# A change to a kernel

A Trainium2 kernel in raw Bass. Each change is traced through the code before it is run; then its result is given, and at the end why.

## The inputs

From the reference program:

~~~python
D_MODEL = 1024
BATCH = 1
SEQ = 256
DEPTH = 2
GRID_W = 64
CTX_LEN = 256
HEAD_DIM = 64
BRANCH_W = 512
N_BRANCH = 3
A_HEADS = 8
A_KV_HEADS = 2
A_GROUP = A_HEADS // A_KV_HEADS
WINDOW = 128
A_KV_W = A_KV_HEADS * HEAD_DIM
CONV_K = 3
NA_HEADS = 8
NA_ROWS_MAX = 8
NA_COLS = 16
ROPE_BASE = 10000.0
IN_SIZES = (BRANCH_W, A_KV_W, A_KV_W, BRANCH_W, BRANCH_W, BRANCH_W, BRANCH_W, BRANCH_W, BRANCH_W, N_BRANCH * D_MODEL)
IN_COLS = sum(IN_SIZES)
FFN_DENSE = 2816
N_EXPERTS = 8
TOP_K = 2
FFN_EXPERT = 3584
MOE_BLOCK = 128
N_DENSE = (DEPTH + 1) // 2
N_MOE = DEPTH // 2
RMS_EPS = 1e-6
kernel_name = "hybrid_gated_window_conv_natten_moe_dit"
_drawn_inputs = setup_inputs
def setup_inputs(seed: int = 0) -> dict:
    key = jax.random.key(seed)
    ks = jax.random.split(key, 24)
    D = D_MODEL
    def nrm(k, shape, s):
        return jax.random.normal(k, shape, jnp.float32) * s
    return {
        "x": nrm(ks[0], (BATCH, SEQ, D), 1.0),
        "c": nrm(ks[1], (BATCH, D), 1.0),
        "ctx": nrm(ks[2], (BATCH, CTX_LEN, D), 1.0),
        "c_ctx": nrm(ks[3], (D,), 1.0),
        "w_ada": nrm(ks[4], (DEPTH, D, 6 * D), 0.5 * D ** -0.5),
        "b_ada": nrm(ks[5], (DEPTH, 6 * D), 0.02),
        "g_pre_mix": 1.0 + nrm(ks[6], (DEPTH, D), 0.02),
        "g_post_mix": 1.0 + nrm(ks[7], (DEPTH, D), 0.02),
        "g_pre_ffn": 1.0 + nrm(ks[8], (DEPTH, D), 0.02),
        "g_post_ffn": 1.0 + nrm(ks[9], (DEPTH, D), 0.02),
        "w_in": nrm(ks[10], (DEPTH, D, IN_COLS), D ** -0.5),
        "b_gate": nrm(ks[11], (DEPTH, N_BRANCH * D), 0.02),
        "sink": nrm(ks[12], (DEPTH, A_HEADS), 0.5),
        "conv_w": nrm(ks[13], (DEPTH, CONV_K, BRANCH_W), CONV_K ** -0.5),
        "rpb": nrm(ks[14], (DEPTH, NA_HEADS, 2 * NA_ROWS_MAX - 1, 2 * NA_COLS - 1), 0.1),
        "w_branch": nrm(ks[15], (DEPTH, N_BRANCH, BRANCH_W, D), BRANCH_W ** -0.5),
        "w_out": nrm(ks[16], (DEPTH, D, D), D ** -0.5),
        "w_gu_dense": nrm(ks[17], (N_DENSE, D, 2 * FFN_DENSE), D ** -0.5),
        "w_dn_dense": nrm(ks[18], (N_DENSE, FFN_DENSE, D), FFN_DENSE ** -0.5),
        "w_router": nrm(ks[19], (N_MOE, D, N_EXPERTS), D ** -0.5),
        "b_router": nrm(ks[20], (N_MOE, N_EXPERTS), 0.01),
        "w_gu_moe": nrm(ks[21], (N_MOE, N_EXPERTS, D, 2 * FFN_EXPERT), D ** -0.5),
        "w_dn_moe": nrm(ks[22], (N_MOE, N_EXPERTS, FFN_EXPERT, D), FFN_EXPERT ** -0.5),
    }
def setup_inputs(seed=0):
    import zlib
    import numpy as np
    out = dict(_drawn_inputs(seed))
    spreads = {}
    factors = {'g_post_mix': 2.933,
     'g_post_ffn': 6.484,
     'b_gate': 3.424,
     'sink': 8.0,
     'rpb': 8.0,
     'b_router': 3.46}
    for name, (base, spread) in spreads.items():
        noise = np.random.default_rng([zlib.crc32(name.encode()), seed]).standard_normal(out[name].shape)
        drawn = base * np.exp(spread * noise) if base else spread * noise
        out[name] = __import__('jax').numpy.asarray(drawn.astype(out[name].dtype))
    for name, factor in factors.items():
        out[name] = (out[name] * factor).astype(out[name].dtype)
    return out
~~~

## The kernel

This version passes the check below. Parts that the changes do not touch are left out, as marked.

~~~python
import numpy as np
import concourse.bass as bass
from concourse import mybir
from contextlib import ExitStack
F32 = mybir.dt.float32
F32R = mybir.dt.float32r
I32 = mybir.dt.int32
ALU = mybir.AluOpType
ACT = mybir.ActivationFunctionType
AX = mybir.AxisListType
P = 128
D = 1024
KT = D // P
SEQ = 256
TOK = 512
# ... lines 16 to 36 left out
RAW_E = 14
# ... lines 38 to 42 left out
V_ALL = 124
def mixer_plan(ada):
    slabs, steps = [], []
# ... lines 46 to 97 left out
ADA_FIRST = 8
ADA_STOP = 11
ADA_MIXER = [(0, s) for s in range(ADA_FIRST, ADA_SLABS)] + [(1, s) for s in range(ADA_SLABS - 2 * ADA_STOP)]
ADA_ORDER = [s for i in range(ADA_FIRST // 2) for s in (i, ADA_FIRST // 2 + i)]
# ... lines 102 to 111 left out
def build_program(nc, a, out):
    ctx = ExitStack()
    with ctx:
        def sb(name, shape, dt=F32):
            return ctx.enter_context(nc.sbuf_tensor(name, shape, dt))
        def sem(name):
            return ctx.enter_context(nc.semaphore(name))
# ... lines 119 to 124 left out
        slabs = sb("slabs", [P, RAW_E, 2048])
        slab_e = [slabs[:, n, :] for n in [4, 5, 6, 7, 8, 9, 10, 11, 12, 13, 0, 1, 2, 3]]
        xm = sb("xm", [P, 2, KT, SEQ])
        M = sb("M", [P, 14336])
        def view(t, at, *shape):
            n = int(np.prod(shape))
            v = t[:, at:at + n]
            if len(shape) == 2:
                v = v.rearrange("p (a b) -> p a b", b=shape[1])
            if len(shape) == 3:
                v = v.rearrange("p (a b c) -> p a b c", b=shape[1], c=shape[2])
            return v
# ... lines 137 to 149 left out
        bias = view(M, 9216, 2, 2, 256)
        hf2 = view(M, 9216, 2, TOK)
        pr = view(M, 10240, 2, TOK)
        sq = view(M, 10240, 2, TOK)
        c_pad = view(M, 12288, KT, 62)
# ... lines 155 to 161 stand in the diff
        stop_buf = [ada_m + [slabs[:, n, :] for n in (4, 5, 0, 1, 2, 3)] + ada_m + [slabs[:, 4, :]],
                    ada_m + [slabs[:, n, :] for n in (6, 7, 8, 9, 0, 1, 2, 3)] + [ada_m[0]]]
        def ada_rows(n):
            return (adr_a if n < ADA_BESIDE_A else adr_c)[:, n % 2, :]
        prT = view(M, 11264, 2, 4, P)
        rs = view(M, 11264, TOK)
        sd = view(M, 11776, TOK)
        dg = view(M, 11776, 4, P)
        gt = view(M, 12800, 2, TOK)
        gt3 = view(M, 12800, 3, TOK)
        tmp = view(M, 13824, TOK)
        hfa = view(M, 0, KT, SEQ)
        xt = view(M, 0, D)
        ht = view(M, 2048, 2, D)
# ... lines 176 to 188 left out
        ident = sb("ident", [P, P])
# ... lines 190 to 195 left out
        mean = sb("mean", [P, P])
        sel = sb("sel", [P, 32])
        eps = sb("eps", [P, 1])
        root = sb("root", [P, 2, 4])
        tab = sb("tab", [1, 1])
        vec = sb("vec", [P, 2, V_ALL])
        cc = sb("cc", [P, KT, 2])
# ... lines 203 to 211 left out
        posi = sb("posi", [P, 4], I32)
        xs = nc.dram_tensor("moe_rows", (MAX_JOBS + 1, CAP, D), F32).ap()
        ys = nc.dram_tensor("moe_out", (MAX_JOBS, TG, 32, D), F32).ap()
        pp = [ctx.enter_context(nc.psum_tensor(f"pp{i}", [P, 512], F32)) for i in range(2)]
# ... lines 216 to 223 stand in the diff
        stop_rows = sem("stop_rows")
# ... lines 225 to 232 stand in the diff
        sq_added = sem("sq_added")
        dg_done, cast_done = sem("dg_done"), sem("cast_done")
        scaled, affine, h_split = sem("scaled"), sem("affine"), sem("h_split")
        x_upd = sem("x_upd")
        ob_split, m_split = sem("ob_split"), sem("m_split")
        scores_done, pre_done, exp_done = sem("scores_done"), sem("pre_done"), sem("exp_done")
        probs_done, pT_done, pT_copied, pv_done = sem("probs_done"), sem("pT_done"), sem("pT_copied"), sem("pv_done")
        o_hi, o_split = sem("o_hi"), sem("o_split")
        bias_in, bias_ready = [sem("bias_in0"), sem("bias_in1")], sem("bias_ready")
        silu_done, gu_taken, hF_done = sem("silu_done"), sem("gu_taken"), sem("hF_done")
        act_self, dve_self, pool_self = sem("act_self"), sem("dve_self"), sem("pool_self")
        rt_pe, rt_act, rt_dve, routed, ht_copied = sem("rt_pe"), sem("rt_act"), sem("rt_dve"), sem("routed"), sem("ht_copied")
        zeroed, zero_out, pos_ready, xs_in, x_full, y_out = (sem(n) for n in ("zeroed", "zero_out", "pos_ready", "xs_in", "x_full", "y_out"))
        rows_back = [[sem(f"rows_back{c}{n}") for n in range(2)] for c in range(2)]
        ys_ready = sem("ys_ready")
        f_y, f_tok, f_sq, f_sum, f_sd, f_diag, f_t = (sem(n) for n in ("f_y", "f_tok", "f_sq", "f_sum", "f_sd", "f_diag", "f_t"))
        y_bank = [S + T, pp + O]
        half_gath = sem("half_gath")
        og_ready, og_T, og_copied = sem("og_ready"), sem("og_T"), sem("og_copied")
        e_raw = [sem(f"e_raw{i}") for i in range(RAW_E)]
        e_used, e_onehot, e_gath, e_xg = sem("e_used"), sem("e_onehot"), sem("e_gath"), sem("e_xg")
        e_silu, e_h, e_T, e_hT = sem("e_silu"), sem("e_h"), sem("e_T"), sem("e_hT")
        e_yb = sem("e_yb")
        out_done = sem("out_done")
# ... lines 257 to 259 left out
        nmain, nbr = ADA_FIRST, 0
# ... lines 261 to 303 left out
        def plan_mixer(l):
# ... lines 305 to 307 left out
            rows = []
# ... lines 309 to 314 left out
            for slots, (what, i, u) in flow:
# ... lines 316 to 325 left out
                rows.append(dict(slots=slots, scale=rows[-1]["slots"] if rows else [], what=what, i=i, u=gu, g=ga, t=t, bank=bank,
                                 use=use[bank], l=l))
                bank = 1 - bank
            assert len(rows) % 2 == 0
            mixer_steps[l] = rows
        t = ADA_FIRST
# ... lines 332 to 346 left out
                use[b] += DN_STAGE // 2
        plan_stop(1)
        plan_mixer(1)
        T_DENSE, USE_DENSE = t, list(use)
        step_of = {(l, r["what"], r["i"]): r for l in range(2) for r in mixer_steps[l]}
        ada_mix = [step_of[0, "ada", i]["g"] for i in ADA_MIXER]
        ada_src = {}
        filled = [32] * 4
        def place(g, buf, j, after):
            filled[j] += 16
            ada_src[g] = (buf, j, filled[j], after)
        for n, g in enumerate(ada_mix):
            if n < ADA_BESIDE_A:
                place(g, ada_a[n % 2], n % 2, ada_use[ada_mix[n - 2]] if n >= 2 else ADA_FIRST + 2)
# ... lines 361 to 385 left out
            def link(self, ins):
                self.eng.wait_ge(self.s, self.mark(ins))
        def loop(eng, n, body, own=None, first=False):
            k0 = 0
            if first:
# ... lines 391 to 404 left out
                own.base, own.k = start + (n - 1 - k0) * per[0], 0
            body(n - 1, True)
        block = ctx.enter_context(nc.Block())
# ... lines 408 to 415 stand in the diff
                    buf, j, _, after = ada_src[g]
                    sp.wait_ge(tile_done, after)
                    sp.dma_start(buf, src[arr][idx, :, :]).then_inc(ada_full[j], 16)
                    return
                n = ring_of[g]
                if n >= 2:
# ... lines 422 to 439 stand in the diff
            sp.dma_start(cmask[:], a["cmask"]).then_inc(consts_in, 16)
            sp.dma_start(wr[:], a["w_router"]).then_inc(consts_in, 16)
            sp.dma_start(br[:], a["b_router"]).then_inc(consts_in, 16)
            def load_stop(b, n, after):
                sp.wait_ge(tile_done, after)
                sp.dma_start(stop_buf[b][n], a["w_main"][stop_main[b] + n, :, :]).then_inc(stop_full[n], 16)
# ... lines 446 to 462 left out
            def expert_slab(e, i, r):
                sp.dma_start(slab_e[i % RAW_E], a["w_moe"][bass.ds(e * JOB_SLABS + r, 1), :, :]
                             .rearrange("a p n -> (a p) n")).then_inc(e_raw[i % RAW_E], 16)
            sp.wait_ge(tile_done, step_of[1, "br", (2, KT - 1)]["t"])
            for i in range(6):
                expert_slab(0, i, i)
            sp.wait_ge(tile_done, T_DENSE)
            for i in range(6, RAW_E):
                expert_slab(0, i, i)
            sp.wait_ge(routed, 1)
            last = sp.value_load(jobs[0:1, N_LIST + 1:N_LIST + 2], min_val=MIN_JOBS - 1, max_val=MAX_JOBS - 1)
            def rows_of(j):
                sp.dma_start(xt[0:CAP, :], xs[bass.ds(j, 1), :, :].rearrange("a p n -> (a p) n")).then_inc(x_full, 16)
            for i in range(RAW_E, JOB_SLABS, 2):
                sp.wait_ge(e_used, i + 1)
                expert_slab(0, i, i)
                if i == 2 * RAW_E - 2:
                    sp.wait_ge(xs_in, 16 * 4)
                    rows_of(1)
            def job(j, more):
                e = sp.value_load(jobs[0:1, bass.ds(j, 1)], min_val=0, max_val=NE - 1)
                for i in range(0, JOB_SLABS, 2):
                    sp.wait_ge(e_used, j * JOB_SLABS + (i + 1))
                    expert_slab(e, i, i)
                    if i == 12 and more:
                        sp.wait_ge(e_gath, j + 1)
# ... lines 489 to 492 left out
            for k in (0, KT // 2):
                sp.wait_ge(x_upd, 8 * 3 + k + KT // 2)
                sp.dma_start(out[:, k:k + KT // 2, :], xm[:, 0, k:k + KT // 2, :]).then_inc(out_done, 16)
            sp.wait_ge(out_done, 32)
        @block.gpsimd
        def _(pool):
            own = Own(pool, pool_self)
            pool.memset(eps[:], EPS).then_inc(eps_ready, 1)
            pool.memset(mean[:], 1.0 / D).then_inc(eps_ready, 1)
# ... lines 502 to 516 left out
            pool.wait_ge(tile_done, t_gu[0] + 4)
# ... lines 518 to 540 left out
        def _(act):
            own = Own(act, act_self)
            nxt = [0]
            def split_hi(slot, rslot, half, w, gval, tdep):
                if half == 0:
                    act.wait_ge(raw_full[rslot], gval)
                if tdep is not None:
                    act.wait_ge(tile_done, tdep)
                act.activation(wsp[:, slot, 0, 0:w], raw[:, rslot, half * w:half * w + w], ACT.Copy
                               ).then_inc(hi_done, 1)
            def split_to(u, row=None):
                while nxt[0] <= u and nxt[0] < N_UNITS and (row is None or ready(nxt[0], row)):
                    n = nxt[0]
                    split_hi(n % 4, n // 2 % 2, n % 2, width[n], 16 * (n // 4 + 1), last_use[n - 4] if n >= 4 else None)
                    nxt[0] += 1
            def stage_ahead(u0, t0, w, i, s, last):
                if last and s == 1:
                    split_to(nxt[0] + 1)
# ... lines 559 to 564 left out
                    nxt[0] += 2
            def use_table(func):
                act.activation(tab[:], eps[0:1, :], func)
            act.wait_ge(vec_in, 32)
# ... lines 569 to 578 stand in the diff
                elif n:
                    act.wait_ge(sum_done, 8 * n + k - 1)
                elif k >= 4:
                    act.wait_ge(sum_done, k - 3)
                dst = sq[:, k % 2, 0:N] if n else sq4[:, k % 4, 0:N]
                if len(src.shape) == 3:
                    dst = dst.rearrange("p (a b) -> p a b", b=SEQ)
                act.activation(dst, src, ACT.Square).then_inc(sq_done, 1)
            def start():
# ... lines 588 to 609 stand in the diff
                act.wait_ge(scaled, 8 * (n // 2) + k + 1)
                for s in range(N // SEQ):
                    c = slice(SEQ * s, SEQ * s + SEQ)
                    dst = hfa[:, k, :] if n == 6 else hx[:, 0, k, c]
                    act.activation(dst, gt[:, k % 2, c], ACT.Identity, bias=mod[:, l, 3 * which, k, s:s + 1]
                                   ).then_inc(affine, 1)
            def prenorm(n, l, which, N, hcount):
                for k in range(KT):
                    act.wait_ge(x_upd, 8 * hcount[0] + k + 1)
                    square(xm[:, :, k, :] if N == TOK else xm[:, 0, k, :], n, k, N)
                norm_root(n, N)
                if n < 6:
                    act.wait_ge(tile_done, t_stop[n // 4] + ADA_STOP)
                    act.activation(adr_f[:, 0, :], O[0][:, 0:256], ACT.Copy).then_inc(stop_rows, 1)
# ... lines 624 to 627 left out
            def load_bias(l, head):
                act.dma_start(bias[:, head % 2, :, :], a["rpb_rows"][l, head]).then_inc(bias_in[head % 2], 16)
            def attn(l, b, s):
                units = attn_units(l)
                nqt = (TOK if l == 0 else SEQ) // P
                for half in range(2):
                    n = 2 * (s - 1) + half
                    if 0 <= n < len(units):
# ... lines 636 to 640 left out
                        act.activation(prT[:, half, 0:kts, :], T[half][:, 0:kts * P].rearrange("p (a b) -> p a b", b=P),
                                       ACT.Copy).then_inc(pT_copied, 1)
                for half in range(2):
                    n = 2 * s + half
                    if n < len(units):
                        tt, qt, _ = units[n]
                        w = unit_base[l, b] + n
                        N = TOK if qt < 2 else SEQ
# ... lines 649 to 659 left out
                if 0 <= 2 * (s - 3) < len(units) and units[2 * (s - 3)][1] == nqt - 1:
# ... lines 661 to 663 left out
                    act.activation(o_br[2 * b][:, 0, tt, 0:nqt * P], O[ot % 2][:, 0:nqt * P], ACT.Copy).then_inc(o_hi, 1)
            def mixer(l, nn, hcount):
                nq = TOK if l == 0 else SEQ
                for row in mixer_steps[l]:
# ... lines 668 to 673 left out
                    def take(dst, s=None, scale=1.0, func=ACT.Copy, **kw):
                        act.wait_ge(tile_done, row["t"])
                        act.activation(dst, s if s is not None else src[:, 0:nq], func, scale=scale, **kw
                                       ).then_inc(taken[bank], 1)
                    if what == "ada":
                        n = ADA_MIXER.index(i)
                        if n >= 2:
                            act.wait_ge(tile_done, step_of[l, "ada_t", ADA_MIXER[n - 2]]["t"])
# ... lines 682 to 715 left out
                    elif what == "wout":
                        act.wait_ge(tile_done, row["t"])
                        if i == 0:
                            use_table(ACT.Sqrt)
                        if i == 0 and l == 0:
                            act.wait_ge(m_split, 8)
                            act.dma_start(xm[:], a["x_both"]).then_inc(x_back, 16)
# ... lines 723 to 727 left out
            def ffn():
                for h in range(2):
# ... lines 730 to 733 left out
                    def body(i, last):
                        for s in range(2):
                            stage_ahead(u0, t0, 1024, i, s, last)
                            act.wait_ge(tile_done, t0 + 4 * i + 2 * s + 1)
                            act.activation(gt[:, s, :], S[s][:, :], ACT.Silu).then_inc(silu_done, 1)
# ... lines 739 to 742 left out
                    if h == 0:
# ... lines 744 to 746 left out
                        def body(i, last):
                            for s in range(2):
                                stage_ahead(u0, t0, w, i, s, last)
                                act.wait_ge(tile_done, t0 + 4 * i + 2 * s + 2)
# ... lines 751 to 769 left out
            act.dma_start(ctab[:], a["routing"]).then_inc(rc_in, 16)
# ... lines 771 to 791 left out
            def channels(j, first=False, more=True):
# ... lines 793 to 795 left out
                for u in range(JOB_SLABS if more else JOB_SLABS - RAW_E):
# ... lines 797 to 809 left out
                    act.activation(tge[:, q % 2, 2, :], T[q % 2][:, 0:P], ACT.Silu).then_inc(e_silu, 1)
                    if not more and q == 1:
                        act.wait_ge(y_out, j * 64 + 64)
                        act.activation(tab[:], eps[0:1, :], ACT.Copy).then_inc(ys_ready, 1)
# ... lines 814 to 818 left out
            def job(j, first=False):
# ... lines 820 to 822 left out
                act.activation(yb[:, 0:2, :], O[0][:, :].rearrange("p (a b) -> p a b", b=256), ACT.Copy).then_inc(e_yb, 1)
                act.activation(yb[:, 2, :], O[1][:, 0:256], ACT.Copy).then_inc(e_yb, 1)
# ... lines 825 to 834 left out
            act.activation(yb[:, 0:2, :], O[0][:, :].rearrange("p (a b) -> p a b", b=256), ACT.Copy).then_inc(e_yb, 1)
# ... lines 836 to 840 left out
            for n in range(2):
                act.wait_ge(f_sum, n + 1)
                act.activation(rt[:, 178 + n:179 + n], rt[:, 204 + n:205 + n], ACT.Sqrt, scale=1.0 / D, bias=eps[:]).then_inc(f_sd, 1)
        @block.vector
        def _(dve):
# ... lines 846 to 851 left out
            def split_to(u, row=None):
                while nxt[0] <= u and nxt[0] < N_UNITS and (row is None or ready(nxt[0], row)):
                    n = nxt[0]
                    split_lo(n + 1, n % 4, n // 2 % 2, n % 2, width[n])
                    nxt[0] += 1
# ... lines 857 to 868 left out
            own.link(dve.scalar_tensor_tensor(cf[:], cf[:], 1.0, cc[:], ALU.add, ALU.mult))
            dve.tensor_scalar(c32[:, :, 0:2], cf[:], 0.5, None, ALU.mult).then_inc(c_ready, 1)
            def mod_add(l, first, src):
                n = src.shape[1] // 2
                b = vec[:, l, V_BADA + 2 * first:V_BADA + 2 * first + n].rearrange("p (a c) -> p a c", c=1).to_broadcast([P, n, 2])
                dst = mod[:, l].rearrange("p a b c -> p (a b) c")[:, 2 * first:2 * first + n, :]
                return dve.tensor_tensor(dst, src.rearrange("p (a c) -> p a c", c=2), b, ALU.add)
            def stop_mods(b, cols):
                dve.wait_ge(cols_done, ADA_FIRST + b + 1)
                s0 = ADA_SLABS - (2 - b) * ADA_STOP
                dst = mod[:, 1].rearrange("p a b c -> p (a b) c").rearrange("p (s h) c -> p h s c", h=2)[:, :, s0:s0 + ADA_STOP, :]
                bias_s = vec[:, 1, V_BADA:V_BADA + 48].rearrange("p (s h) -> p h s", h=2)
# ... lines 881 to 883 left out
            def am_part(l, part, k0=0, n=KT):
                v = (V_GPRE, V_GPOST, V_GPREF, V_GPOSTF)[part] + k0
                gv = vec[:, l, v:v + n].rearrange("p (a c) -> p a c", c=1).to_broadcast([P, n, 2])
# ... lines 887 to 890 left out
            def gate_bias(l):
                dve.tensor_scalar(bgh[:], vec[:, l, V_BGATE:V_BGATE + 24], 0.5, None, ALU.mult).then_inc(mod_ready, 1)
            def add_square(n, k, N):
# ... lines 894 to 898 left out
                dve.tensor_tensor(rs[:, 0:N], sq[:, 0, 0:N] if k == 1 else rs[:, 0:N], sq[:, k % 2, 0:N], ALU.add
                                  ).then_inc(sq_added, 2 if k == 1 else 1)
            def token_roots(n, N):
                dve.wait_ge(sd_done, n + 1)
# ... lines 903 to 912 stand in the diff
                        dve.wait_ge(h_split, 8 * (n // 2) + k - 1)
                for s in range(ns):
                    c = slice(SEQ * s, SEQ * s + SEQ)
                    ins = dve.scalar_tensor_tensor(gt[:, k % 2, c], xm[:, s, k, :], am[:, 2 * which, k, s:s + 1],
                                                   factor[:, c], ALU.mult, ALU.mult)
# ... lines 918 to 921 left out
            def lo_step(n, l, which, N, k):
                ns = N // SEQ
                dve.wait_ge(affine, aff[0] + (k + 1) * ns)
                for s in range(ns):
# ... lines 926 to 928 left out
                    if s == ns - 1:
                        ins.then_inc(h_split, 1)
                    else:
# ... lines 932 to 939 stand in the diff
                        own.link(mod_add(0, s, cols_bank[i][:, 4 * s:4 * s + 4]))
                    own.link(am_part(0, 0, 2 * i, 2))
# ... lines 942 to 951 stand in the diff
                for k in range(KT + 1):
                    if k < KT:
                        scale_step(n, which, N, k)
# ... lines 955 to 958 left out
            def postnorm(n, l, which, N, src):
                token_roots(n, N)
                if n == 1:
                    dve.wait_ge(x_back, 16)
                at = {}
                for k in range(KT + 1):
                    if k < KT:
                        if k >= 3:
                            dve.wait_ge(x_upd, 8 * pm[0] + k - 2)
                        at[k] = own.mark(dve.tensor_tensor(gt3[:, k % 3, 0:N], src[:, k, 0:N], R[:, 0:N], ALU.mult))
                    if k:
                        dve.wait_ge(dve_self, at[k - 1])
                        for s in range(N // SEQ):
                            c = slice(SEQ * s, SEQ * s + SEQ)
                            ins = dve.scalar_tensor_tensor(xm[:, s, k - 1, :], gt3[:, (k - 1) % 3, c], am[:, 2 * which + 1, k - 1, s:s + 1],
                                                           xm[:, s, k - 1, :], ALU.mult, ALU.add)
# ... lines 975 to 980 left out
            def scale_probs(l, b, s):
                units = attn_units(l)
                for half in range(2):
                    n = 2 * s + half
                    if n < len(units):
                        w = unit_base[l, b] + n
                        N = TOK if units[n][1] < 2 else SEQ
# ... lines 988 to 993 left out
            def attn(l, b, s):
                units = attn_units(l)
                nqt = (TOK if l == 0 else SEQ) // P
                for half in range(2):
                    n = 2 * s + half
                    if n < len(units):
                        tt, qt, _ = units[n]
                        w = unit_base[l, b] + n
                        N = TOK if qt < 2 else SEQ
# ... lines 1003 to 1026 left out
            def mixer(l):
                nq = TOK if l == 0 else SEQ
                mg = xm[:].rearrange("p s (h k) c -> p (s h) (k c)", k=2) if l == 0 else xm[:, 1, :, :]
                for row in mixer_steps[l]:
# ... lines 1031 to 1038 left out
                    if what in ("rope_q", "rope_k"):
                        v = qa[:, i, 0:SEQ] if what == "rope_q" else ka[:, 0:SEQ]
                        dve.wait_ge(tile_done, row["t"])
# ... lines 1042 to 1047 left out
                    elif what == "ada_t":
                        dve.wait_ge(tile_done, row["t"])
                        mod_add(i[0], i[1], src[:, 0:4]).then_inc(taken[bank], 1)
                    elif what == "gc":
                        dve.wait_ge(tile_done, row["t"])
# ... lines 1053 to 1062 left out
                    elif what == "gb":
                        dve.wait_ge(tile_done, row["t"])
# ... lines 1065 to 1071 left out
                    elif what == "br":
                        r, n = i
                        dve.wait_ge(tile_done, row["t"])
# ... lines 1075 to 1092 left out
            def ffn():
                for h in range(2):
# ... lines 1095 to 1099 left out
                    def body(i, last):
                        for s in range(2):
                            stage_ahead(u0, 1024, i, s, last)
                            dve.wait_ge(tile_done, t0 + 4 * i + 2 * s + 2)
                            dve.wait_ge(silu_done, f0 + 2 * i + s + 1)
                            dve.tensor_tensor(hf2[:, s, :], gt[:, s, :], T[s][:, :], ALU.mult).then_inc(gu_taken, 1)
# ... lines 1106 to 1124 left out
                    else:
                        for n in range(KT):
                            split_to(u0 + 2 * n + 3)
                            dve.wait_ge(tile_done, t_dn[1] + 2 * n + 2)
# ... lines 1129 to 1163 left out
            dve.wait_ge(rc_in, 16)
# ... lines 1165 to 1231 left out
            def job(j):
# ... lines 1233 to 1235 left out
                for q in range(GU_GROUPS):
                    dve.wait_ge(e_silu, j * 2 * GU_GROUPS + (2 * q + 1))
                    dve.tensor_tensor(hse[:, q % 2, 0:2, :], tge[:, q % 2, 0:2, :],
                                      S[q % 2][:, :].rearrange("p (a b) -> p a b", b=256)[:, :, P:256], ALU.mult).then_inc(e_h, 1)
                    dve.wait_ge(e_silu, j * 2 * GU_GROUPS + (2 * q + 2))
                    dve.tensor_tensor(hse[:, q % 2, 2, :], tge[:, q % 2, 2, :], T[q % 2][:, P:256], ALU.mult).then_inc(e_h, 1)
# ... lines 1242 to 1253 left out
            dve.tensor_copy(yb[:, 2, :], O[1][:, 0:256]).then_inc(e_yb, 1)
# ... lines 1255 to 1263 left out
            for n in range(2):
                dve.wait_ge(f_sd, n + 1)
                own.link(dve.reciprocal(rt[:, 180 + n:181 + n], rt[:, 178 + n:179 + n]))
                dve.tensor_scalar(diag[:, n, :], ident[:], rt[:, 180 + n:181 + n], None, ALU.mult).then_inc(f_diag, 1)
            for k in range(KT):
                dve.wait_ge(f_t, k // 2 + 1)
                dve.scalar_tensor_tensor(xm[:, 0, k, :], y_bank[0][k // 2][:, SEQ * (k % 2):SEQ * (k % 2) + SEQ],
                                         am[:, 3, k, 0:1], xm[:, 0, k, :], ALU.mult, ALU.add).then_inc(x_upd, 1)
        @block.tensor
        def _(pe):
            mm = pe.matmul
            def split_mm(dst, w_hi, w_lo, x_hi, x_lo, first, last):
                mm(dst, w_hi, x_hi, start=first, stop=False)
                mm(dst, w_hi, x_lo, start=False, stop=False)
                return mm(dst, w_lo, x_hi, start=False, stop=last)
            def first_pair(banks, slots, done, ks=range(KT)):
                for k in ks:
                    pe.wait_ge(h_split, 8 * done + k + 1)
                    for bank, slot in zip(banks, slots):
                        ins = split_mm(bank[:, :], wsp[:, slot, 0, P * k:P * k + P], wsp[:, slot, 1, P * k:P * k + P],
                                       hx[:, 0, k, :], hx[:, 1, k, :], k == 0, k == KT - 1)
                        if k == KT - 1:
                            ins.then_inc(tile_done, 1)
            def keep_up(n, bank=T[1]):
                for _ in range(n):
                    mm(bank[:, 0:P], mean[:], mean[:], start=True, stop=True)
            def token_sums(src, N, first, last):
                for b in range(N // P):
# ... lines 1292 to 1301 stand in the diff
                for k in range(KT):
                    r0 = 32 * (k % 4)
                    ins = mm(O[0][r0:r0 + 32, 0:256], c_pad[:, k, 30 - 2 * n:62 - 2 * n], stop_buf[b][n][:, 256 * k:256 * k + 256],
                             start=(n == 0 and k < 4), stop=(n == ADA_STOP - 1 and k >= 4))
                ins.then_inc(tile_done, 1)
            def stop_turn(b, cols):
                pe.wait_ge(stop_rows, b + 1)
                for h in range(2):
                    ins = mm(cols[:, 32 * h:32 * h + 2 * ADA_STOP], adr_f[:, 0, P * h:P * h + P], sel[:, 0:2 * ADA_STOP], start=True, stop=True)
                ins.then_inc(cols_done, 1)
            def norm_sum_added(n, N):
                pe.wait_ge(sq_added, 7 * (n // 2) + 7)
                token_sums(rs, N, True, False).then_inc(sum_done, 4)
                pe.wait_ge(sq_done, 8 * n + 8)
                token_sums(sq[:, 1, :], N, False, True).then_inc(sum_done, 4)
                if n < 5:
                    stop_product(n // 2, 0)
                else:
                    keep_up(5)
# ... lines 1321 to 1330 stand in the diff
                for k in range(KT):
                    norm_sum(n, k, TOK)
                    stop_product(b, k + 3)
                norm_cast(n, TOK)
# ... lines 1335 to 1337 left out
                stop_turn(b, (pp[1], T[0])[b])
                keep_up(3)
            def ada_product(dst, w):
                for k in range(KT):
                    r0 = 32 * (k % 4)
                    ins = mm(dst[r0:r0 + 32, 0:256], c32[:, k, :], w[:, 256 * k:256 * k + 256], start=(k < 4), stop=(k >= 4))
                return ins
            def ada_turn(dst, col, rows):
                for h in range(2):
                    ins = mm(dst[:, bass.ds(col + 2 * h, 2)], rows[:, P * h:P * h + P], sel[:, 0:2], start=True, stop=True)
                return ins
            def start():
                def products(i):
                    for j in (2 * i, 2 * i + 1):
# ... lines 1352 to 1359 stand in the diff
                def first(i):
                    pe.wait_ge(lo_done, 2)
                    first_pair([pp[0], pp[1]], [0, 1], 0, range(2 * i, 2 * i + 2))
                keep_up(8)
# ... lines 1364 to 1379 stand in the diff
                if 2 * s < len(units):
                    tt, qt, _ = units[2 * s]
                    w = base + 2 * s
# ... lines 1383 to 1392 left out
                    N = (TOK - k0) // 2
                    for c in range(2):
                        for half in range(2):
                            h = slice(HD * half, HD * half + HD)
                            ins = mm(S[half][:, N * c:N * c + N], q[h, :], keys[h, k0 + N * c:k0 + N * c + N], start=True, stop=True)
# ... lines 1398 to 1420 left out
                if 0 <= 2 * (s - 1) < len(units):
                    qt = units[2 * (s - 1)][1]
                    kts = 4 if qt < 2 else 2
                    for half in range(2):
# ... lines 1425 to 1428 left out
                        for k in range(kts):
                            ins = pe.transpose(T[half][:, P * k:P * k + P], pr[:, half, P * k:P * k + P], ident[:])
                        ins.then_inc(pT_done, 1)
            def mixer(l, nn, hs):
                nq = TOK if l == 0 else SEQ
                for row in mixer_steps[l]:
# ... lines 1435 to 1454 left out
                    if what == "ada":
                        buf, j, full, _ = ada_src[row["g"]]
                        pe.wait_ge(ada_full[j], full)
                        ins = ada_product(dst, buf)
                    elif what == "ada_t":
                        wait_taken(pe, step_of[l, "ada", i])
                        ins = ada_turn(dst, 0, ada_rows(ADA_MIXER.index(i)))
                    elif what in ("rope_q", "rope_k"):
# ... lines 1463 to 1469 stand in the diff
                        for k in range(4):
                            ins = pe.transpose(dst[:, P * k:P * k + P], vat[:, P * k:P * k + P], ident[:])
                    elif what == "vn":
                        s, tp = i
                        for q in range(2):
                            tk = slice(P * (2 * tp + q), P * (2 * tp + q) + P)
                            d = dst[:, 256 * q:256 * q + 256]
                            for k in range(KT):
                                sl = (u + k // 4) % 4
                                wh, wl = (wsp[:, sl, part, 256 * (k % 4):256 * (k % 4) + 256] for part in range(2))
                                mm(d, hx[:, 0, k, tk], wh, start=(k == 0), stop=False)
                                mm(d, hx[:, 0, k, tk], wl, start=False, stop=False)
                                ins = mm(d, hx[:, 1, k, tk], wh, start=False, stop=(k == KT - 1))
                    else:
# ... lines 1484 to 1494 left out
                        N = TOK if what in ("ka", "va", "kn") else nq
# ... lines 1496 to 1500 left out
                    ins.then_inc(tile_done, 1)
                norm_sum_added(nn, nq)
            def ffn():
                for h in range(2):
                    u0, nF, f0 = u_gu[h], F_HALF[h], h * F_HALF[0]
                    def body(i, last, first=False):
                        for s in range(2):
# ... lines 1508 to 1510 left out
                            for part, bank in ((0, S[s]), (1, T[s])):
# ... lines 1512 to 1520 left out
                                ins.then_inc(tile_done, 1)
# ... lines 1522 to 1527 left out
                    def down(i, s):
                        for part in range(2):
# ... lines 1530 to 1539 left out
                            ins.then_inc(tile_done, 1)
# ... lines 1541 to 1586 left out
            mm(O[0][:, 48:56], ones, A1, start=False, stop=True).then_inc(rt_pe, 1)
            mm(T[1][:, 0:NE], mean[:], mean[:, 0:NE], start=True, stop=True).then_inc(e_used, RAW_E)
# ... lines 1589 to 1598 left out
            def job(j, first=False, more=True):
# ... lines 1600 to 1615 left out
                pe.wait_ge(e_xg, 1 if first else 2 * j + 2)
# ... lines 1617 to 1780 left out
def _lay_out(inp):
    col = lambda v: v.reshape(-1, P).T
    vec = []
# ... lines 1784 to 1788 left out
    w_main, w_br, w_dn0, w_dn1 = _pack_dense(inp)
# ... lines 1790 to 1813 left out
~~~

## The check

Each version is built for the chip and then run in the instruction-level simulator with its race detector on. The run must end, and the outputs must be finite and agree with the reference within bounds. A version can fail by a data race, a semaphore race, a deadlock, NaN or inf, wrong values, a read of memory that it has not written, or a refusal by the build. The simulator fills memory that was never written with NaN and refuses most reads of bytes that still belong to an earlier tile. The race detector takes semaphore waits and drains, with what follows from them, as order. Queue order serves between TensorE's matmuls and transposes, except in the row-tile case below; on another engine it does not order a compute instruction's write after an earlier compute instruction's read, whatever the distance. It also counts as data races, when nothing orders them, two engines on one PSUM bank and 32-partition quadrant, reads included; two matmuls from different row tiles of one tiling mode into one bank and quadrant; and two Pool instructions in which different Q7 cores both read or both write the same 16 partitions, the cores being counted from each operand's start partition. A wait on an engine's compute instruction covers its earlier compute instructions. Most reads of SBUF or PSUM bytes last written under another tensor's name are refused, padding included.

## Change 1, to the kernel above

~~~diff
--- before.py
+++ after.py
@@ -155,7 +155,7 @@
         c32 = c_pad[:, :, 30:62]
         sq4 = view(M, 9216, 4, TOK)
         adr_s, adr_a, adr_c, adr_f = (view(M, c, 2, 256) for c in (0, 9216, 2048, 4096))
-        ada_s = [view(M, 512 + 2048 * j, 2048) for j in range(4)]
+        ada_s = [view(M, 512 + 2048 * j, 2048) for j in range(4)] + [slabs[:, n, :] for n in range(4)]
         ada_a = [xm[:, h, :, :].rearrange("p a b -> p (a b)") for h in range(2)]
         ada_c = view(M, 0, 2048)
         ada_m = [view(M, 2048 * j, 2048) for j in range(2)]
@@ -216,8 +216,8 @@
         S = [ctx.enter_context(nc.psum_tensor(f"S{i}", [P, 512], F32)) for i in range(2)]
         T = [ctx.enter_context(nc.psum_tensor(f"T{i}", [P, 512], F32)) for i in range(2)]
         O = [ctx.enter_context(nc.psum_tensor(f"O{i}", [P, 512], F32)) for i in range(2)]
-        cols_bank = T + O
-        R = S[1]
+        cols_bank = T + T
+        R, R0 = S[1], O[0]
         raw_full = [sem(f"raw_full{i}") for i in range(2)]
         ada_full, first_mod = [sem(f"ada_full{j}") for j in range(4)], sem("first_mod")
         stop_full = [sem(f"stop_full{n}") for n in range(ADA_STOP)]
@@ -225,8 +225,8 @@
         hi_done, lo_done = sem("hi_done"), sem("lo_done")
         tile_done = sem("tile_done")
         taken = [sem(f"taken{i}") for i in range(2)]
-        consts_in, vec_in = sem("consts_in"), sem("vec_in")
-        x_in, x_back, rc_in = [sem("x_in0"), sem("x_in1")], sem("x_back"), sem("rc_in")
+        consts_in, vec_in, ident_in = sem("consts_in"), sem("vec_in"), sem("ident_in")
+        x_in, x_back, rc_in = [sem(f"x_in{k}") for k in range(4)], sem("x_back"), sem("rc_in")
         c_ready, eps_ready = sem("c_ready"), sem("eps_ready")
         row_copied, cols_done, mod_ready = sem("row_copied"), sem("cols_done"), sem("mod_ready")
         sq_done, sum_done, sd_done = sem("sq_done"), sem("sum_done"), sem("sd_done")
@@ -408,8 +408,6 @@
         @block.sync
         def _(sp):
             src = {"main": a["w_main"], "br": a["w_br"], "dn0": a["w_dn0"], "dn1": a["w_dn1"]}
-            sp.dma_start(cc[:], a["c_both"]).then_inc(vec_in, 16)
-            sp.dma_start(vec[:], a["vec"]).then_inc(vec_in, 16)
             def load(g):
                 arr, idx, w, raw_only = order[g]
                 if raw_only:
@@ -422,18 +420,19 @@
                     sp.wait_ge(lo_done, 2 * n - 2)
                 sp.dma_start(raw[:, n % 2, 0:w], src[arr][idx, :, :]).then_inc(raw_full[n % 2], 16)
             def load_ada(j):
-                if j >= 4:
-                    sp.wait_ge(tile_done, j - 3)
-                sp.dma_start(ada_s[j % 4], a["w_main"][ADA_ORDER[j], :, :]).then_inc(ada_full[j % 4], 16)
-            for k in (0, KT // 2):
-                sp.dma_start(xm[:, :, k:k + KT // 2, :], a["x_both"][:, :, k:k + KT // 2, :]).then_inc(x_in[k // 4], 16)
-            for j in range(4):
+                sp.dma_start(ada_s[j], a["w_main"][ADA_ORDER[j], :, :]).then_inc(ada_full[j % 4], 16)
+            for n in range(4):
+                sp.dma_start(xm[:, :, 2 * n:2 * n + 2, :], a["x_both"][:, :, 2 * n:2 * n + 2, :]).then_inc(x_in[n], 16)
+                if n == 0:
+                    sp.dma_start(cc[:], a["c_both"]).then_inc(vec_in, 16)
+                    sp.dma_start(vec[:], a["vec"]).then_inc(vec_in, 16)
+            sp.dma_start(ident[:], a["ident"]).then_inc(ident_in, 16)
+            for j in range(2):
                 load_ada(j)
             load(0)
-            for j in range(4, ADA_FIRST):
+            for j in range(2, ADA_FIRST):
                 load_ada(j)
             load(1)
-            sp.dma_start(ident[:], a["ident"]).then_inc(consts_in, 16)
             sp.dma_start(rot[:], a["rot"]).then_inc(consts_in, 16)
             sp.dma_start(ctab[:], a["cossin"]).then_inc(consts_in, 16)
             sp.dma_start(wmask[:], a["wmask"]).then_inc(consts_in, 16)
@@ -569,10 +568,7 @@
             act.activation(cf[:], cc[:], ACT.Tanh, scale=0.5).then_inc(c_ready, 1)
             def norm_root(n, N):
                 act.wait_ge(sum_done, 8 * (n + 1))
-                if n == 0:
-                    act.activation(sd[:, 0:N], O[1][:, 0:N], ACT.Sqrt, bias=eps[:]).then_inc(sd_done, 1)
-                else:
-                    act.activation(root[:, 0, 0:N // P], O[1][:, 0:N // P], ACT.Sqrt, bias=eps[:]).then_inc(sd_done, 1)
+                act.activation(root[:, 0, 0:N // P], O[1][:, 0:N // P], ACT.Sqrt, bias=eps[:]).then_inc(sd_done, 1)
             def square(src, n, k, N):
                 if n in (1, 3, 5) and k >= 2:
                     act.wait_ge(sq_added, 7 * (n // 2) + k - 1)
@@ -588,22 +584,20 @@
                 act.wait_ge(eps_ready, 3)
                 use_table(ACT.Sqrt)
                 for k in range(KT):
-                    act.wait_ge(x_in[k // 4], 16)
+                    act.wait_ge(x_in[k // 2], 16)
                     square(xm[:, :, k, :], 0, k, TOK)
                 norm_root(0, TOK)
                 def rows(i):
                     for j in (2 * i, 2 * i + 1):
                         act.wait_ge(tile_done, j + 1)
                         act.activation(adr_s[:, j % 2, :], S[j % 2][:, 0:256], ACT.Copy).then_inc(row_copied, 1)
-                rows(0)
                 for i in range(ADA_FIRST // 2):
-                    if i + 1 < ADA_FIRST // 2:
-                        rows(i + 1)
+                    rows(i)
+                    if i == 0:
+                        split_to(1)
                     act.wait_ge(first_mod, i + 1)
                     for k in (2 * i, 2 * i + 1):
                         affine_step(0, 0, 0, TOK, k)
-                    if i == 1:
-                        split_to(1)
                 act.wait_ge(mod_ready, 1)
                 use_table(ACT.Exp)
             def affine_step(n, l, which, N, k):
@@ -903,10 +897,10 @@
                 own.link(dve.reciprocal(root[:, 1, 0:N // P], root[:, 0, 0:N // P]))
                 for b in range(N // P):
                     dve.tensor_scalar(dg[:, b, :], ident[:], root[:, 1, b:b + 1], float(D), ALU.mult, ALU.mult).then_inc(dg_done, 1)
-                dve.wait_ge(cast_done, n)
+                dve.wait_ge(cast_done, n + 1)
             def scale_step(n, which, N, k):
                 ns = N // SEQ
-                factor = R if n else rs
+                factor = R if n else R0
                 if k >= 2:
                     dve.wait_ge(affine, aff[0] + (k - 1) * ns)
                     if n < 6:
@@ -932,8 +926,8 @@
                         own.mark(ins)
             def start():
                 gate_bias(0)
-                dve.wait_ge(sd_done, 1)
-                own.link(dve.reciprocal(rs[:], sd[:]))
+                dve.wait_ge(ident_in, 16)
+                token_roots(0, TOK)
                 for i in range(ADA_FIRST // 2):
                     dve.wait_ge(cols_done, 2 * i + 2)
                     for s in (i, ADA_FIRST // 2 + i):
@@ -942,10 +936,10 @@
                     dve.memset(tmp[0:1, 1:2], 0.0).then_inc(first_mod, 1)
                     scale_step(0, 0, TOK, 2 * i)
                     scale_step(0, 0, TOK, 2 * i + 1)
+                    if i == 0:
+                        split_to(1)
                     lo_step(0, 0, 0, TOK, 2 * i)
                     lo_step(0, 0, 0, TOK, 2 * i + 1)
-                    if i == 1:
-                        split_to(1)
                 aff[0] += KT * 2
             def prenorm(n, l, which, N):
                 token_roots(n, N)
@@ -1292,10 +1286,10 @@
                     ins = mm(O[1][:, b:b + 1], src[:, P * b:P * b + P], mean[:, 0:1], start=(first and b == 0), stop=(last and b == N // P - 1))
                 return ins
             def norm_cast(n, N):
-                before = [0, 4, 8, 12, 16, 18][n - 1]
+                before = [0, 4, 8, 12, 16, 20, 22][n]
                 for b in range(N // P):
                     pe.wait_ge(dg_done, before + b + 1)
-                    ins = mm(R[:, P * b:P * b + P], mean[:], dg[:, b, :], start=True, stop=True)
+                    ins = mm((R if n else R0)[:, P * b:P * b + P], mean[:], dg[:, b, :], start=True, stop=True)
                 ins.then_inc(cast_done, 1)
             def stop_product(b, n):
                 pe.wait_ge(stop_full[n], 16 * (b + 1))
@@ -1321,10 +1315,7 @@
                 norm_cast(n, N)
             def norm_sum(n, k, N):
                 pe.wait_ge(sq_done, 8 * n + k + 1)
-                if n == 0:
-                    mm(O[1][:, 0:N], mean[:], sq4[:, k % 4, 0:N], start=(k == 0), stop=(k == KT - 1)).then_inc(sum_done, 1)
-                    return
-                token_sums(sq[:, k % 2, :], N, k == 0, k == KT - 1).then_inc(sum_done, 1)
+                token_sums(sq[:, k % 2, :] if n else sq4[:, k % 4, :], N, k == 0, k == KT - 1).then_inc(sum_done, 1)
             def stop(b, n):
                 stop_product(b, 1)
                 stop_product(b, 2)
@@ -1352,8 +1343,10 @@
                         if j >= 2:
                             pe.wait_ge(row_copied, j - 1)
                         pe.wait_ge(ada_full[j % 4], 16 * (j // 4 + 1))
-                        ada_product(S[j % 2], ada_s[j % 4]).then_inc(tile_done, 1)
+                        ada_product(S[j % 2], ada_s[j]).then_inc(tile_done, 1)
                 def turns(i):
+                    if i >= 2:
+                        pe.wait_ge(first_mod, i - 1)
                     for j in (2 * i, 2 * i + 1):
                         pe.wait_ge(row_copied, j + 1)
                         ada_turn(cols_bank[i], 4 * ADA_ORDER[j], adr_s[:, j % 2, :]).then_inc(cols_done, 1)
@@ -1364,16 +1357,18 @@
                 for k in range(KT):
                     norm_sum(0, k, TOK)
                 products(0)
+                norm_cast(0, TOK)
                 turns(0)
                 products(1)
                 turns(1)
+                first(0)
                 products(2)
                 turns(2)
-                first(0)
+                first(1)
                 products(3)
                 turns(3)
-                for i in range(1, 4):
-                    first(i)
+                first(2)
+                first(3)
             def attn(l, b, s):
                 units = attn_units(l)
                 base = unit_base[l, b]
@@ -1463,7 +1458,7 @@
                         wait_taken(pe, step_of[l, "qa" if what == "rope_q" else "ka", i])
                         v = qa[:, i, 0:SEQ] if what == "rope_q" else ka[:, 0:SEQ]
                         if i == 0:
-                            pe.wait_ge(consts_in, 16 * 7)
+                            pe.wait_ge(consts_in, 16 * 6)
                         ins = mm(dst[:, 0:SEQ], rot[:], v, start=True, stop=True)
                     elif what == "va_t":
                         wait_taken(pe, step_of[l, "va", 0])
~~~

### Trace

**Step 1. The hunks in order.**
- `ada_s`: eight buffers, four in M at columns 512 to 8703 and four in `slabs` 0 to 3.
- `cols_bank = T + T`; new `R0 = O[0]`.
- Semaphores: `ident_in` added, `x_in` grows from two to four.
- SP: the `cc` and `vec` loads move, and `xm` comes in four parts. `load_ada` loses its `tile_done` wait, and `ident` increments `ident_in`.
- ACT: norm 0 takes its root from `O[1][:, 0:4]`; `rows(i)` and `split_to(1)` are reordered.
- DVE: `cast_done` wait becomes n + 1; norm 0 uses `token_roots` and the factor `R0`; `split_to(1)` moves.
- PE: `before` table, cast into `R0`, norm 0 through `token_sums`, product from `ada_s[j]`, a `first_mod` wait in `turns`, new order in `start`, `consts_in` at 16 * 6.

**Step 2. Space of the new buffers.** Each slab is 2048 fp32 columns, the width that `ada_product` reads (256 * 8). M's four end at 512 + 4 * 2048 = 8704, below `sq4` at 9216. Which views share slabs 0 to 3 (`hx`, `wsp`, `o_br`) is in left-out lines. If `hx` or `wsp` lay there, the affine or split writes for i = 0 would meet `ada_s[4]`. The order of `stop_buf[1]`, with 6 to 9 ahead of 0 to 3, hints at `hx` in 6 to 9, but no printed line settles it. This stays open and carries no finding.

**Step 3. Does each `ada_full` wait still identify its DMA?** SP now runs `load_ada(0)`, `load_ada(1)`, `load(0)`, then `load_ada(2)` to `load_ada(7)`. The body is only `sp.dma_start(ada_s[j], ...).then_inc(ada_full[j % 4], 16)`. `load(0)` has ring number 0, so the printed `if n >= 2` wait is not taken. No wait is left on SP between j = 0 and j = 4.
- j = 0 fills M 512 and increments `ada_full[0]` by 16.
- j = 4 fills slab 0 and increments the same `ada_full[0]` by 16.
- PE for j = 0 executes `pe.wait_ge(ada_full[0], 16)`.

Before the change, j = 4 waited for `tile_done >= 1`, which is product 0. That product itself waited for `ada_full[0] >= 16`, so the first DMA's full count was in before the second could add. Now both may be in flight. The Trainium skill's DMA page ("Why a DMA increments its semaphore by 16") says that up to 16 engines post their +1 independently. It says that two DMAs in flight on one semaphore let the wait for the first pass early on the second's increments. For example, 12 from j = 0 and 4 from j = 4 make 16 while part of buffer 0 is stale.

Can the common SP queue order them? The same page says completion is not FIFO per issuing engine, and that only the completion semaphore orders. Engine by engine, the strongly ordered increments keep the order, but one engine may post both of its increments before another posts its first. The sum can therefore still be mixed.

The pair j = 3 and j = 7 has the same shape on `ada_full[3]`. The wait for j = 7 is at 32, the total of both, and would be sound by itself. The four waits at 16 are the unsound ones: different increments can meet them.

**Step 4. Could another wait delay j = 4 until product 0?** SP's path up to `load_ada(4)` holds the `xm` loads, `cc`, `vec`, `ident`, `ada` 0 to 3 and `load(0)`. None waits on a PE or ACT result. PE's product 0 comes after eight `norm_sum` calls, which need squares of all four `x_in` parts. That makes early issue of j = 4 all the more likely. Nothing closes the question of step 3.

**Step 5. The other shared semaphores.** `vec_in` is waited at 32, the sum of its two DMAs. Each `x_in[n]` has one DMA, waited at 16, and `x_in[k // 2]` covers k = 2n and 2n + 1. `ident_in` has one DMA. `consts_in` now counts `rot`, `ctab`, `wmask`, `cmask`, `wr`, `br`: six, matching 16 * 6. Waits on it in left-out lines cannot be checked.

**Step 6. Norm 0 through the token path.** `token_sums` writes `O[1]` columns 0 to 3. Only the very first has start, and it clears the bank's bits, so columns 1 to 3 overwrite and then accumulate. Eight increments bring `sum_done` to 8. ACT writes `root`, DVE takes the reciprocal and raises `dg_done` to 4, and PE casts with `before` = 0. The next table entries 4, 8, 12, 16, 20, 22 follow 4 increments for each of norms 0 to 4 and 2 for norm 5. `cast_done` gains one at norm 0, so n + 1 agrees. The value is (1/D) * D / root, as wanted. `dg` occupies 11776 to 12287 and ends where `c_pad` begins.

**Step 7. Banks in `start`.** Turns write T0, T1, T0, T1. `turns(2)` waits for `first_mod >= 1`, and DVE's linked `mod_add` for i = 0 ends before that memset. `turns(3)` waits for 2 in the same way. `O[0]` is written only by the cast, and DVE reads it after `cast_done`. The scale step then has one PSUM tensor input, which is legal. `keep_up(8)` into T1 precedes every turn on the PE queue.

**Step 8. Liveness.** PE: products(0), cast, turns(0), products(1), turns(1), first(0).
- `turns(1)` needs `row_copied` 4, so ACT must pass `first_mod` 1 and the affine steps for k = 0 and 1.
- These need `scaled` 1 and 2, which DVE gives after `cols_done` 2, from `turns(0)`.
- `first(0)` needs `lo_done` 2 and `h_split` 2, both before DVE's wait on `cols_done` 4.
- The last trip: `turns(3)` gets `row_copied` 8 after `first_mod` 3, which needs `cols_done` 6 from `turns(2)`.

No cycle appears. `adr_s[0]` is rewritten for j = 2 only after `tile_done` 3, issued behind `turns(0)` on PE.

**Step 9. `ident` on PE.** The transposes no longer rely on `consts_in`. PE has waited for `dg_done`, which follows DVE's `ident_in` wait, so the load is ordered.

**Step 10. Weighing.** The norm rewrite, the T-bank turns and the wait order hold together. The removed `tile_done` wait leaves `ada_full[0..3] >= 16` open to increments of two unordered DMAs, on every schedule that the program permits from its start. A stale weight read is a possible consequence, but the ambiguous wait is met first, at product 0. The slab aliasing remains unproved and ranks below. The forecast is a semaphore race on `ada_full`.

Verdict before the run: it fails with a semaphore race (chance of passing: 12 in 100).

### Result

The version failed with a semaphore race.

~~~text
SemaphoreRace: PE (I-6820) waits for semaphore $102 ada_full0 >= 16, which can be met by SP (I-59) (incremented it to 16) and also by SP (I-64) (incremented it to 32): on hardware the wait may pass after either.
~~~

## Trying a fix

Step 3 found this. The waiter in the message is PE at `ada_full0 >= 16`, for product 0; SP's I-59 (to 16) and I-64 (to 32) are the loads for j = 0 and j = 4. Each of the eight loads needs its own semaphore, and `filled` must then start at 16.

~~~diff
--- before.py
+++ after.py
@@ -220,5 +220,5 @@
         R, R0 = S[1], O[0]
         raw_full = [sem(f"raw_full{i}") for i in range(2)]
-        ada_full, first_mod = [sem(f"ada_full{j}") for j in range(4)], sem("first_mod")
+        ada_full, first_mod = [sem(f"ada_full{j}") for j in range(ADA_FIRST)], sem("first_mod")
         stop_full = [sem(f"stop_full{n}") for n in range(ADA_STOP)]
         stop_rows = sem("stop_rows")
@@ -352,5 +352,5 @@
         ada_mix = [step_of[0, "ada", i]["g"] for i in ADA_MIXER]
         ada_src = {}
-        filled = [32] * 4
+        filled = [16] * 4
         def place(g, buf, j, after):
             filled[j] += 16
@@ -421,5 +421,5 @@
                 sp.dma_start(raw[:, n % 2, 0:w], src[arr][idx, :, :]).then_inc(raw_full[n % 2], 16)
             def load_ada(j):
-                sp.dma_start(ada_s[j], a["w_main"][ADA_ORDER[j], :, :]).then_inc(ada_full[j % 4], 16)
+                sp.dma_start(ada_s[j], a["w_main"][ADA_ORDER[j], :, :]).then_inc(ada_full[j], 16)
             for n in range(4):
                 sp.dma_start(xm[:, :, 2 * n:2 * n + 2, :], a["x_both"][:, :, 2 * n:2 * n + 2, :]).then_inc(x_in[n], 16)
@@ -1343,5 +1343,5 @@
                         if j >= 2:
                             pe.wait_ge(row_copied, j - 1)
-                        pe.wait_ge(ada_full[j % 4], 16 * (j // 4 + 1))
+                        pe.wait_ge(ada_full[j], 16)
                         ada_product(S[j % 2], ada_s[j]).then_inc(tile_done, 1)
                 def turns(i):
~~~

Every start load now has one semaphore and one wait at its full count of 16. Later loads on the first two wait for `tile_done` past the start products, and `place` counts 32 for the first of them. Four more semaphores should fit. The main risk is the open point of step 2: slabs 0 to 3 may alias `hx` or `wsp`, whose early writes would then race with products 4 to 7. A left-out use of `ada_full` is a smaller risk. Chance of passing: 73 in 100.

The patched version passed the check.

The run confirms that the patch cures the fault and keeps all eight buffers in flight; it was not run on a chip. It gives up nothing of the change, at the price of four semaphores. "Each of the eight loads needs its own semaphore" is too strong: a `tile_done` wait on SP before each of j = 4 to 7, as before the change, would also serve, but would give up the overlap. That later loads on `ada_full[0]` wait "past the start products" rests in part on a left-out `place` call.

## Why change 1 failed

A wait for a count of DMA increments is sound only if an increment that it does not count is ordered after the wait or after the increments that it counts. The message names the two increments that can meet the wait, and the skill's DMA page gives the ground: the engines finish independently. Before the change, `sp.wait_ge(tile_done, j - 3)` held j = 4 behind product 0, which had waited for the first load. A chip could multiply with stale weights (not run).

The trace in hindsight. The forecast of the trace was right. Step 3 decided it, and step 4 excluded an indirect order; both hold. Recounted: 512 + 4 * 2048 = 8704, six loads on `consts_in`, and 0, 4, 8, 12, 16, 20, 22 in `before`. Step 3's "ring number 0" rests on the left-out `ring_of`, and step 2's hint about `hx` is a guess. The patched version keeps `ada_s` in `slabs` 0 to 3, the turns in `T + T` and `R0`, so the open slab doubt and the order in `start` are settled for the simulator only.

To carry over. When a change gives DMAs more buffers and drops the wait that spaced them, check each wait that counts only some of the DMAs on its semaphore: the increments it does not count must be ordered after the wait or after those it counts. A semaphore for each DMA in flight is one cure; a wait for the total of all, as on `vec_in`, is sound too. Where the semaphores are divided anew, later counts must start from the new total.
